# A change to a kernel

A Trainium2 kernel in Tile for eight cores. Each change is traced through the code before it is run; then its result is given, and at the end why.

## The inputs

From the reference program:

~~~python
D_MODEL = 1024
BATCH = 1
SEQ = 4096
DEPTH = 2
N_HEADS = 16
N_KV_HEADS = 4
HEAD_DIM = 64
GROUP = N_HEADS // N_KV_HEADS
ATTN_WIDTH = N_HEADS * HEAD_DIM
KV_WIDTH = N_KV_HEADS * HEAD_DIM
WINDOW = 128
BLOCK = 128
ATTN_IN = 2 * ATTN_WIDTH + 2 * KV_WIDTH
POOL_WIDTH = D_MODEL
POOL_WINDOWS = (2, 4, 8, 16)
N_POOL_GROUPS = len(POOL_WINDOWS)
POOL_GC = POOL_WIDTH // N_POOL_GROUPS
POOL_IN = 2 * POOL_WIDTH
N_MIXERS = 2
N_A = (DEPTH + 1) // 2
N_B = DEPTH // 2
EPS = 1e-6
kernel_name = "hybrid_swa_sink_multiscale_pool"
_drawn_inputs = setup_float32
def setup_float32(seed: int = 0) -> dict:
    key = jax.random.key(0)
    ks = jax.random.split(key, 12)
    out_scale = 1.0 / math.sqrt(2.0 * DEPTH)
    x = jax.random.normal(ks[0], (BATCH, SEQ, D_MODEL), jnp.float32)
    norm_g = 1.0 + 0.05 * jax.random.normal(ks[1], (DEPTH, D_MODEL), jnp.float32)
    attn_w_in = jax.random.normal(ks[2], (N_A, D_MODEL, ATTN_IN), jnp.float32) * D_MODEL ** -0.5
    attn_sinks = 0.5 * jax.random.normal(ks[3], (N_A, N_HEADS), jnp.float32)
    attn_w_out = jax.random.normal(ks[4], (N_A, ATTN_WIDTH, D_MODEL), jnp.float32) * ATTN_WIDTH ** -0.5 * out_scale
    pool_w_in = jax.random.normal(ks[5], (N_B, D_MODEL, POOL_IN), jnp.float32) * D_MODEL ** -0.5
    pool_w_mix = jax.random.normal(ks[6], (N_B, N_POOL_GROUPS, POOL_GC, POOL_GC), jnp.float32) * POOL_GC ** -0.5
    pool_scale = 1.0 + 0.1 * jax.random.normal(ks[7], (N_B, POOL_WIDTH), jnp.float32)
    pool_w_out = jax.random.normal(ks[8], (N_B, POOL_WIDTH, D_MODEL), jnp.float32) * POOL_WIDTH ** -0.5 * out_scale
    final_g = 1.0 + 0.05 * jax.random.normal(ks[9], (D_MODEL,), jnp.float32)
    return {"x": x, "norm_g": norm_g, "attn_w_in": attn_w_in, "attn_sinks": attn_sinks,
            "attn_w_out": attn_w_out, "pool_w_in": pool_w_in, "pool_w_mix": pool_w_mix,
            "pool_scale": pool_scale, "pool_w_out": pool_w_out, "final_g": final_g}
def setup_float32(seed=0):
    import zlib
    import numpy as np
    out = dict(_drawn_inputs(seed))
    spreads = {}
    factors = {'norm_g': 2.839, 'attn_sinks': 31.392}
    for name, (base, spread) in spreads.items():
        noise = np.random.default_rng([zlib.crc32(name.encode()), seed]).standard_normal(out[name].shape)
        drawn = base * np.exp(spread * noise) if base else spread * noise
        out[name] = __import__('jax').numpy.asarray(drawn.astype(out[name].dtype))
    for name, factor in factors.items():
        out[name] = (out[name] * factor).astype(out[name].dtype)
    return out
def setup_inputs():
    return {k: jnp.asarray(v).astype(jnp.bfloat16) for k, v in setup_float32(0).items()}
~~~

## The kernel

This version passes the check below.

~~~python
from contextlib import ExitStack
import ml_dtypes
import numpy as np
import concourse.bass as bass
from concourse import mybir
from concourse.libnrt import get_dma_mask_from_physical, logical_to_physical_core_id
BF = mybir.dt.bfloat16
F32 = mybir.dt.float32
U8 = mybir.dt.uint8
ALU = mybir.AluOpType
ACTF = mybir.ActivationFunctionType
AX = mybir.AxisListType
ENG = mybir.EngineType
EPS = 1e-6
NCORE = 8
TOK = 512
NB = 4
D = 1024
KT = 8
WINDOWS = (2, 4, 8, 16)
HALO = 16
PW = 130
def input_shard_spec():
    return {"x": (None, ("core_a", "core_b", "hbm"), None)}
def _tables():
    bf = ml_dtypes.bfloat16
    ident = np.eye(128, dtype=np.float32).astype(bf)
    qi = np.arange(128)[:, None]
    kj = np.arange(128)[None, :]
    upper = (kj > qi).astype(np.uint8)
    neg = np.zeros((NCORE, 128, 128), np.float32)
    neg[0] = -1e28
    cur = np.zeros((128, 4, 128), np.float32)
    prev = np.zeros((128, 4, 128), np.float32)
    head = np.zeros((128, 4, 128), np.float32)
    t = np.arange(128)
    for g, w in enumerate(WINDOWS):
        lag = t[None, :] - t[:, None]
        inside = (lag >= 0) & (lag < w)
        eye = lag == 0
        cur[:, g] = inside / w - eye
        head[:, g] = inside / np.minimum(t + 1, w)[None, :] - eye
        prev[:, g] = (lag + 128 < w) / w
    band = 0.5 * np.stack([cur, prev], axis=1)
    first = np.broadcast_to(band[None], (NCORE, *band.shape)).copy()
    first[0, :, 0] = 0.5 * head
    first[0, :, 1] = 0.0
    return ident, upper, neg.astype(bf), band.astype(bf).reshape(128, -1), first.astype(bf).reshape(NCORE, 128, -1)
def _rank_of(arm):
    return arm.logical % NCORE
def _route(arm, rank):
    dst = logical_to_physical_core_id(arm.logical - arm.logical % NCORE + rank, arm.node_id_4)
    return dict(
        pid=dst % NCORE,
        routing_id=arm.pa.rid,
        dma_engine_mask=get_dma_mask_from_physical(arm.pa.phys, dst),
    )
def _arrivals(arm, src, dst):
    base = arm.logical - arm.logical % NCORE
    phys = [logical_to_physical_core_id(base + r, arm.node_id_4) for r in (src, dst)]
    return bin(get_dma_mask_from_physical(*phys)).count("1")
def kernel(tc, ins, outs):
    nc = tc.nc
    out = outs[0]
    ident_np, upper_np, neg_np, band_np, first_np = _tables()
    ident_d = nc.inline_tensor(ident_np, name="c_ident")
    upper_d = nc.inline_tensor(upper_np, name="c_upper")
    neg_d = nc.inline_tensor(neg_np, name="c_neg")
    band_d = nc.inline_tensor(band_np, name="c_band")
    first_d = nc.inline_tensor(first_np, name="c_first")
    x_blk = ins["x"].rearrange("o (n p) d -> n p (o d)", p=128)
    w_in = ins["attn_w_in"].rearrange("o (k p) n -> p (o k) n", p=128)
    w_out = ins["attn_w_out"].rearrange("o (k p) n -> p (o k) n", p=128)
    p_in = ins["pool_w_in"].rearrange("o (k p) n -> p (o k) n", p=128)
    p_rows = ins["pool_w_in"].rearrange("o (k p) n -> k p (o n)", p=128)[:, :, 0:D]
    p_mix = ins["pool_w_mix"].rearrange("o g (c p) d -> p (o g) c d", p=128)
    p_out = ins["pool_w_out"].rearrange("o (k p) n -> p (o k) n", p=128)
    out_v = out.rearrange("o (r b p) d -> p b r (o d)", r=NCORE, b=NB)
    top = ExitStack()
    wp = top.enter_context(tc.sbuf_pool(name="persist", bufs=1))
    ident = wp.tile([128, 128], BF, name="ident")
    upper = wp.tile([128, 128], U8, name="upper")
    neg = wp.tile([128, 128], BF, name="neg")
    ones = wp.tile([128, 128], BF, name="ones")
    band = wp.tile([128, 2, 4, 128], BF, name="band")
    first = wp.tile([128, 2, 4, 128], BF, name="first")
    gb = wp.tile([128, 3, D], BF, name="gb")
    sink_b = wp.tile([128, 16], BF, name="sink_b")
    sink_f = wp.tile([128, 4, 2, 2], F32, name="sink_f")
    nhalf = wp.tile([128, 1], F32, name="nhalf")
    x1 = wp.tile([128, NB, D], F32, name="x1")
    wz = wp.tile([128, KT, D], BF, name="wz")
    wum = wp.tile([128, KT, D], BF, name="wum")
    halo = wp.tile([128, D], BF, name="halo")
    stat = top.enter_context(tc.sbuf_pool(name="stat", bufs=4))
    junkp = top.enter_context(tc.sbuf_pool(name="junk", bufs=2))
    hp = top.enter_context(tc.sbuf_pool(name="hp", bufs=2))
    psA = top.enter_context(tc.psum_pool(name="psA", bufs=3))
    psT = top.enter_context(tc.psum_pool(name="psT", bufs=1))
    class Norm:
        def __init__(self, halves, g, dst, evac):
            self.halves, self.g, self.dst, self.evac = halves, g, dst, evac
            self.ss = stat.tile([128, 3], F32, name="ss")
            self.n = len(halves)
        def square(self, i):
            src = self.halves[i]
            junk = junkp.tile([128, D], BF, name="junk")
            nc.scalar.activation(junk[:, 0:src.shape[-1]], src, ACTF.Square, scale=D ** -0.5, accum_out=self.ss[:, i:i + 1])
        def rstd(self):
            ms = stat.tile([128, 1], F32, name="ms")
            ss = self.ss
            if self.n == 3:
                part = stat.tile([128, 1], F32, name="part")
                nc.gpsimd.tensor_scalar(part[:], ss[:, 0:1], ss[:, 1:2], EPS, ALU.add, ALU.add)
                nc.gpsimd.tensor_tensor(ms[:], part[:], self.ss[:, 2:3], ALU.add)
            else:
                other = self.ss[:, 1:2] if self.n == 2 else 0.0
                nc.gpsimd.tensor_scalar(ms[:], self.ss[:, 0:1], other, EPS, ALU.add, ALU.add)
            self.rs = stat.tile([128, 1], F32, name="rs")
            nc.gpsimd.tensor_tensor(self.rs[:], ms[:], nhalf[:], ALU.pow)
        def scale(self):
            self.h = hp.tile([128, D], BF, name="h")
            for i in range(2):
                cols = slice(i * 512, (i + 1) * 512)
                src = self.halves[i] if self.n == 2 else self.halves[0][:, cols]
                nc.vector.scalar_tensor_tensor(self.h[:, cols], src, self.rs[:], self.g[:, cols], ALU.mult, ALU.mult)
        def transpose(self, tr):
            self.tr = tr
            for k in range(KT):
                nc.tensor.transpose(tr[:, k], self.h[:, k * 128:(k + 1) * 128], ident[:])
        def evacuate(self):
            self.evac(self.dst, self.tr)
    nc.gpsimd.memset(nhalf[:], -0.5)
    nc.gpsimd.memset(ones[:], 1.0)
    nc.gpsimd.memset(halo[:], 0.0)
    sched = tc.manual_schedule(engines={ENG.PE, ENG.DVE, ENG.Activation, ENG.Pool})
    sched.__enter__()
    l1 = ExitStack()
    ap = l1.enter_context(tc.sbuf_pool(name="l1", bufs=1))
    ahp = l1.enter_context(tc.sbuf_pool(name="l1h", bufs=2))
    app4 = l1.enter_context(tc.sbuf_pool(name="l1p", bufs=4))
    x = ap.tile([128, NB, D], BF, name="x")
    wo = ap.tile([128, KT, D], BF, name="wo")
    QT = ap.tile([128, KT, TOK], BF, name="QT")
    KTt = ap.tile([128, 4, TOK], BF, name="KTt")
    kv_out = ap.tile([128, 6, 128], BF, name="kv_out")
    kv_in = ap.tile([128, 6, 128], BF, name="kv_in")
    V = ap.tile([128, NB, 256], BF, name="V")
    gate = ap.tile([128, KT, TOK], BF, name="gate")
    GT = ap.tile([128, KT, TOK], BF, name="GT")
    l1w = ExitStack()
    app = l1w.enter_context(tc.sbuf_pool(name="l1w", bufs=1, side="right"))
    hT = app.tile([128, KT, TOK], BF, name="hT")
    wi = app.tile([128, KT, 2560], BF, name="wi")
    wmix = app.tile([128, 4, 2, 256], BF, name="wmix")
    wus = app.tile([128, D], BF, name="wus")
    wusT = app.tile([128, KT, 128], BF, name="wusT")
    wfold = app.tile([128, D], BF, name="wfold")
    scl = app.tile([128, D], BF, name="scl")
    def load_x(p):
        nc.sync.dma_start(out=x[:, p], in_=x_blk[3 - p])
    load_x(0)
    nc.sync.dma_start(out=gb[:, 0], in_=ins["norm_g"][0:1, :].broadcast_to([128, D]))
    load_x(1)
    nc.sync.dma_start(out=ident[:], in_=ident_d[:, :])
    load_x(2)
    nc.sync.dma_start(out=wi[:, :, 1280:1536], in_=w_in[:, :, 1280:1536])
    load_x(3)
    pid = nc.sync.partition_id()
    nc.sync.dma_start(out=wus[:], in_=p_rows[bass.ds(pid, 1)].rearrange("k p n -> p (k n)"))
    nc.sync.dma_start(out=wmix[:], in_=p_mix)
    nc.sync.dma_start(out=scl[:], in_=ins["pool_scale"][0:1, :].broadcast_to([128, D]))
    nc.sync.dma_start(out=wi[:, :, 1024:1280], in_=w_in[:, :, 1024:1280])
    nc.sync.dma_start(out=upper[:], in_=upper_d[:, :])
    nc.sync.dma_start(out=sink_b[:], in_=ins["attn_sinks"][0:1, :].broadcast_to([128, 16]))
    nc.sync.dma_start(out=neg[:], in_=neg_d[bass.ds(pid, 1)].rearrange("n p d -> p (n d)"))
    nc.sync.dma_start(out=wi[:, :, 0:512], in_=w_in[:, :, 0:512])
    nc.sync.dma_start(out=wi[:, :, 512:1024], in_=w_in[:, :, 512:1024])
    nc.sync.dma_start(out=wi[:, :, 1536:2048], in_=w_in[:, :, 1536:2048])
    nc.sync.dma_start(out=wi[:, :, 2048:2560], in_=w_in[:, :, 2048:2560])
    nc.sync.dma_start(out=wo[:], in_=w_out)
    nc.sync.dma_start(out=gb[:, 1], in_=ins["norm_g"][1:2, :].broadcast_to([128, D]))
    nc.sync.dma_start(out=wz[:], in_=p_in[:, :, D:])
    nc.sync.dma_start(out=band[:].rearrange("p a g t -> p (a g t)"), in_=band_d[:, :])
    nc.sync.dma_start(out=first[:].rearrange("p a g t -> p (a g t)"), in_=first_d[bass.ds(pid, 1)].rearrange("n p d -> p (n d)"))
    nc.sync.dma_start(out=gb[:, 2], in_=ins["final_g"].rearrange("(o d) -> o d", o=1).broadcast_to([128, D]))
    def acc_tile():
        return psA.tile([128, 512], F32, name="acc")
    def tr_tile():
        return acc_tile()[:].bitcast(BF).rearrange("p (k t) -> p k t", k=KT)
    def vproj(p):
        acc = acc_tile()
        for k in range(KT):
            nc.tensor.matmul(acc[:, :256], lhsT=hT[:, k, p * 128:(p + 1) * 128], rhs=wi[:, k, 1280:1536], start=k == 0, stop=k == KT - 1)
        nc.vector.tensor_scalar(V[:, p], acc[:, :256], 0.5, None, ALU.mult)
    def kproj(i):
        acc = acc_tile()
        for k in range(KT):
            nc.tensor.matmul(acc[:], lhsT=wi[:, k, 1024 + i * 128:1024 + (i + 1) * 128], rhs=hT[:, k], start=k == 0, stop=k == KT - 1)
        for s in range(2):
            r = slice(s * 64, (s + 1) * 64)
            nc.scalar.copy(KTt[0:64, 2 * i + s], acc[r])
            nc.vector.tensor_copy(KTt[64:128, 2 * i + s], acc[r])
    def qproj(t):
        acc = acc_tile()
        for k in range(KT):
            nc.tensor.matmul(acc[:], lhsT=wi[:, k, t * 128:(t + 1) * 128], rhs=hT[:, k, 0:TOK], start=k == 0, stop=k == KT - 1)
        nc.scalar.mul(QT[:, t], acc[:], 0.125)
    def zproj(kv, half):
        acc = acc_tile()
        cols = slice(half * 256, (half + 1) * 256)
        for j in range(2):
            c = 1536 + (2 * kv + j) * 128
            for k in range(KT):
                nc.tensor.matmul(acc[:, j * 256:(j + 1) * 256], lhsT=wi[:, k, c:c + 128], rhs=hT[:, k, cols], start=k == 0, stop=k == KT - 1)
        def evac():
            th = junkp.tile([128, 512], F32, name="th")
            nc.scalar.activation(th[:], acc[:], ACTF.Tanh, scale=0.5)
            nc.vector.scalar_tensor_tensor(gate[:, 2 * kv:2 * kv + 2, cols], th[:].rearrange("p (j t) -> p j t", j=2), 1.0, acc[:].rearrange("p (j t) -> p j t", j=2), ALU.add, ALU.mult)
        return evac
    upper_b = upper[:].unsqueeze(1).broadcast_to([128, 4, 128])
    trs = psT.tile([128, 2, 4, 128], BF, name="trs")
    class Unit:
        def __init__(self, n):
            self.n, self.p, self.kv = n, n // 4, n % 4
        def scores(self):
            p, kv = self.p, self.kv
            S = psS.tile([128, 2, 2, 256], F32, name="S")
            for j in range(2):
                for s in range(2):
                    r = slice(s * 64, (s + 1) * 64)
                    q = QT[r, 2 * kv + j, p * 128:(p + 1) * 128]
                    if p == 3:
                        nc.tensor.matmul(S[:, s, j, 128:256], lhsT=ones[r], rhs=neg[r], start=True, stop=False)
                        nc.tensor.matmul(S[:, s, j, 128:256], lhsT=q, rhs=kv_in[r, kv], start=False, stop=True)
                        nc.tensor.matmul(S[:, s, j, 0:128], lhsT=q, rhs=KTt[r, kv, 384:512], start=True, stop=True)
                    else:
                        nc.tensor.matmul(S[:, s, j], lhsT=q, rhs=KTt[r, kv, p * 128:p * 128 + 256], start=True, stop=True)
            self.S = S[:].rearrange("p s j k -> p (s j) k")
            nc.vector.copy_predicated(self.S[:, :, 0:128], upper_b, self.S[:, :, 128:256])
            nc.vector.tensor_copy(self.S[:, :, 128:129], sink_f[:, kv].rearrange("p s j -> p (s j)").unsqueeze(2))
            self.nm = stat.tile([128, 4], F32, name="nm")
            nc.vector.tensor_reduce(self.nm[:], self.S[:, :, 0:129], AX.X, ALU.max, negate=True)
        def exp(self):
            self.den = stat.tile([128, 4], F32, name="den")
            self.P = app4.tile([128, 4, PW], BF, name="P")
            for h in range(4):
                nc.scalar.activation(self.P[:, h, 0:129], self.S[:, h, 0:129], ACTF.Exp, bias=self.nm[:, h:h + 1], accum_out=self.den[:, h:h + 1])
        def normalise(self):
            rc = stat.tile([128, 4], F32, name="rc")
            nc.vector.reciprocal(rc[:], self.den[:])
            nc.gpsimd.tensor_tensor(self.P[:, :, 0:128], self.P[:, :, 0:128], rc[:].unsqueeze(2).broadcast_to([128, 4, 128]), ALU.mult)
        def transpose(self):
            tr = trs[:, self.n % 2]
            for h in range(4):
                nc.tensor.transpose(tr[:, h], self.P[:, h, 0:128], ident[:])
            self.tr = tr
        def evacuate(self):
            self.PT = ahp.tile([128, 4, 128], BF, name="PT")
            nc.scalar.copy(self.PT[:], self.tr)
        def mask(self):
            self.Pc = ahp.tile([128, 4, 128], BF, name="Pc")
            self.Pp = ahp.tile([128, 4, 128], BF, name="Pp")
            nc.gpsimd.affine_select(self.Pp[:], self.PT[:], [[0, 4], [-1, 128]], ALU.is_gt, 0.0, base=0, channel_multiplier=1)
            nc.gpsimd.affine_select(self.Pc[:], self.PT[:], [[0, 4], [1, 128]], ALU.is_ge, 0.0, base=0, channel_multiplier=-1)
        def values(self, O):
            p, kv = self.p, self.kv
            for prev in (True, False):
                src = V[:, p + prev] if p + prev < NB else kv_in[:, 4:6].rearrange("p a b -> p (a b)")
                for s in range(2):
                    r = slice(s * 64, (s + 1) * 64)
                    rhs = (self.Pp if prev else self.Pc)[:, 2 * s:2 * s + 2]
                    nc.tensor.matmul(O[r], lhsT=src[:, kv * 64:(kv + 1) * 64], rhs=rhs, start=prev, stop=not prev)
    def pair_values(pair):
        O = acc_tile()
        for i, u in enumerate(pair):
            u.values(O[:, i * 256:(i + 1) * 256])
        def evac():
            u = pair[0]
            cols = slice(u.p * 128, (u.p + 1) * 128)
            chunks = slice(2 * u.kv, 2 * u.kv + 4)
            nc.vector.tensor_tensor(GT[:, chunks, cols], O[:].rearrange("p (j q) -> p j q", j=4), gate[:, chunks, cols], ALU.mult)
        return evac
    def outproj(p, n):
        acc = acc_tile()
        for t in range(8):
            nc.tensor.matmul(acc[:], lhsT=GT[:, t, p * 128:(p + 1) * 128], rhs=wo[:, t, n * 512:(n + 1) * 512], start=t == 0, stop=t == 7)
        return lambda: nc.vector.tensor_tensor(x1[:, 3 - p, n * 512:(n + 1) * 512], acc[:], x[:, p, n * 512:(n + 1) * 512], ALU.add)
    evac_act = lambda dst, src: nc.scalar.copy(dst, src)
    evac_dve = lambda dst, src: nc.vector.tensor_copy(dst, src)
    ps0_cm = ExitStack()
    ps0 = ps0_cm.enter_context(tc.psum_pool(name="ps0", bufs=3, reuse_waits="tile"))
    norms = [Norm([x[:, p]], gb[:, 0], hT[:, :, p * 128:(p + 1) * 128], evac_act if p % 2 else evac_dve) for p in range(NB)]
    def ps0_tile():
        return ps0.tile([128, KT, 128], BF, name="tr0")[:]
    def fold_transposes():
        tr = tr_tile()
        for c in range(KT):
            nc.tensor.transpose(tr[:, c], wus[:, c * 128:(c + 1) * 128], ident[:])
        nc.scalar.copy(wusT[:], tr)
    def fold():
        for half in range(2):
            acc = acc_tile()
            for gg in range(2):
                g = 2 * half + gg
                for c in range(2):
                    nc.tensor.matmul(acc[:, gg * 256:(gg + 1) * 256], lhsT=wusT[:, 2 * g + c], rhs=wmix[:, g, c], start=c == 0, stop=c == 1)
            cols = slice(half * 512, (half + 1) * 512)
            nc.vector.tensor_tensor(wfold[:, cols], acc[:], scl[:, cols], ALU.mult)
    def gather_fold():
        with tc.collective(replica_groups=[list(range(NCORE))], shared_outs=[wum[:]], sems=1) as cc:
            inc = cc.remote_dma_broadcast_einops(wum[:], wfold[:], remote_sem=cc.sems[0], repeat="R p f -> S p R f")
            cc.wait_inc(cc.sems[0], inc, acquire=[wum[:]])
    def pass_on(dst, src, stream):
        with tc.collective(replica_groups=[list(range(NCORE))], shared_outs=[dst], sems=1, stream=stream) as cc:
            for arm in tc.SwitchCoreId([ENG.Pool]):
                rank = _rank_of(arm)
                cc.remote_dma(dst, src, remote_sem=cc.sems[0], **_route(arm, (rank + 1) % NCORE))
                cc.wait_inc(cc.sems[0], _arrivals(arm, (rank + 7) % NCORE, rank), acquire=[dst])
    warm = acc_tile()
    for _ in range(12):
        nc.tensor.matmul(warm[:], lhsT=ones[:], rhs=halo[:, 0:512], start=True, stop=True)
    norms[0].square(0)
    norms[0].rstd()
    norms[0].scale()
    norms[1].square(0)
    norms[1].rstd()
    for p in range(NB):
        norms[p].transpose(ps0_tile())
        if p + 1 < NB:
            norms[p + 1].scale()
        norms[p].evacuate()
        if p + 2 < NB:
            norms[p + 2].square(0)
            norms[p + 2].rstd()
        if p == 1:
            fold_transposes()
        if p:
            vproj(p - 1)
    vproj(NB - 1)
    fold()
    ps0_cm.close()
    psS_cm = ExitStack()
    psS = psS_cm.enter_context(tc.psum_pool(name="psS", bufs=2, reuse_waits="tile"))
    kproj(0)
    kproj(1)
    nc.gpsimd.tensor_copy(kv_out[:, 4:6].rearrange("p a b -> p (a b)"), V[:, 0])
    nc.gpsimd.tensor_copy(kv_out[:, 0:4], KTt[:, :, 0:128])
    nc.vector.tensor_copy(sink_f[:].rearrange("p kv s j -> p kv j s"), sink_b[:].rearrange("p (kv j s) -> p kv j s", kv=4, j=2))
    l2 = ExitStack()
    st = {}
    def open_l2():
        l1w.close()
        bp = l2.enter_context(tc.sbuf_pool(name="l2a", bufs=1, side="right", reuse_waits="tile"))
        st["h2T"] = bp.tile([128, KT, TOK], BF, name="h2T")
        st["gate2"] = bp.tile([128, KT, TOK], BF, name="gate2")
        st["wpout"] = bp.tile([128, KT, D], BF, name="wpout")
        nc.sync.dma_start(out=st["wpout"][:], in_=p_out)
        st["v"] = bp.tile([128, NB, D], BF, name="v")
    def vproj2(b, n):
        acc = acc_tile()
        for k in range(KT):
            nc.tensor.matmul(acc[:], lhsT=st["h2T"][:, k, b * 128:(b + 1) * 128], rhs=wum[:, k, n * 512:(n + 1) * 512], start=k == 0, stop=k == KT - 1)
        def evac():
            nc.scalar.copy(st["v"][:, b, n * 512:(n + 1) * 512], acc[:])
        return evac
    def zproj2(b, half):
        acc = acc_tile()
        toks = slice(b * 128, (b + 1) * 128)
        for j in range(4):
            c = (4 * half + j) * 128
            for k in range(KT):
                nc.tensor.matmul(acc[:, j * 128:(j + 1) * 128], lhsT=wz[:, k, c:c + 128], rhs=st["h2T"][:, k, toks], start=k == 0, stop=k == KT - 1)
        def evac():
            th = junkp.tile([128, 512], F32, name="th")
            nc.scalar.activation(th[:], acc[:], ACTF.Tanh, scale=0.5)
            nc.vector.scalar_tensor_tensor(st["gate2"][:, 4 * half:4 * half + 4, toks], th[:].rearrange("p (j t) -> p j t", j=4), 1.0, acc[:].rearrange("p (j t) -> p j t", j=4), ALU.add, ALU.mult)
        return evac
    def exchange():
        pass_on(halo[128 - HALO:128], st["v"][128 - HALO:128, 3], "halo")
    n2 = {}
    def out_block(p, n):
        b = 3 - p
        add = outproj(p, n)
        def evac():
            add()
            if n == 0:
                n2[b] = Norm([x1[:, b, 0:512], x1[:, b, 512:D]], gb[:, 1], None, evac_dve)
            return lambda: n2[b].square(n)
        return evac
    def h2_transpose(b):
        n2[b].dst = st["h2T"][:, :, b * 128:(b + 1) * 128]
        n2[b].transpose(tr_tile())
        return n2[b].evacuate
    units = [Unit(n) for n in range(16)]
    plan = {
        0: [(zproj, 0, 0), (gather_fold,), (zproj, 1, 0)],
        1: [(zproj, 2, 0), (pass_on, kv_in[:], kv_out[:], "kv"), (zproj, 3, 0)],
        2: [(zproj, 0, 1), (zproj, 1, 1)],
        3: [(out_block, 0, 0), (out_block, 0, 1)],
        4: [(zproj, 2, 1), (zproj, 3, 1)],
        5: [(out_block, 1, 0), (open_l2,), (out_block, 1, 1), (h2_transpose, 3)],
        6: [(vproj2, 3, 0), (vproj2, 3, 1), (zproj2, 3, 0)],
        7: [(zproj2, 3, 1), (exchange,), (out_block, 2, 0), (h2_transpose, 2), (out_block, 2, 1)],
        8: [(vproj2, 2, 0), (vproj2, 2, 1)],
    }
    def run(step, *args):
        after = step(*args)
        while after:
            after = after()
    rstds = {4: 3, 6: 2, 8: 1}
    scales = {5: 3, 7: 2}
    for t in range(4):
        qproj(t)
    for u in units[0:2]:
        u.scores()
    for u in units[0:2]:
        u.exp()
    for t in range(4, 8):
        qproj(t)
    for u in units[0:2]:
        u.normalise()
    held = None
    for m in range(9):
        ahead, here, behind = units[2 * m + 2:2 * m + 4], units[2 * m:2 * m + 2], units[2 * m - 2:2 * m] if m else []
        for u in ahead:
            u.scores()
        after = held() if held else None
        held = None
        if m in scales:
            n2[scales[m]].scale()
        for u in here:
            u.transpose()
        lead, *rest = plan[m]
        evac = lead[0](*lead[1:])
        if behind:
            gated = pair_values(behind)
        for u in ahead[:1]:
            u.exp()
        if after:
            after()
        for u in ahead[:1]:
            u.normalise()
        after = evac()
        for u in ahead[1:]:
            u.exp()
        for u in here:
            u.evacuate()
        if behind:
            gated()
        for u in ahead[1:]:
            u.normalise()
        for u in here:
            u.mask()
        if after:
            after()
        if m in rstds:
            n2[rstds[m]].rstd()
        for step in rest[:-1]:
            run(*step)
        held = rest[-1][0](*rest[-1][1:])
        if m == 5:
            held = held()
    n2[1].scale()
    held()
    psS_cm.close()
    psB = l2.enter_context(tc.psum_pool(name="psB", bufs=4, reuse_waits="tile"))
    def acc_tile():
        return psB.tile([128, 512], F32, name="accb")
    run(out_block, 3, 0)
    run(out_block, 3, 1)
    run(h2_transpose, 1)
    l1.close()
    cp = l2.enter_context(tc.sbuf_pool(name="l2b", bufs=1, reuse_waits="tile"))
    gate2, v, wpout = st["gate2"], st["v"], st["wpout"]
    y = cp.tile([128, NB, D], BF, name="y")
    recv = cp.tile([128, NB, NCORE - 1, D], BF, name="recv")
    mT = [cp.tile([128, KT, 128], BF, name=f"mT{i}") for i in range(2)]
    def mix(b, halves=(0, 1)):
        table = band if b else first
        before = v[:, b - 1] if b else halo[:]
        for half in halves:
            acc = acc_tile()
            for j in range(4):
                c = 4 * half + j
                cols = slice(c * 128, (c + 1) * 128)
                nc.tensor.matmul(acc[:, j * 128:(j + 1) * 128], lhsT=before[:, cols], rhs=table[:, 1, c // 2], start=True, stop=False)
                nc.tensor.matmul(acc[:, j * 128:(j + 1) * 128], lhsT=v[:, b, cols], rhs=table[:, 0, c // 2], start=False, stop=True)
            part = slice(4 * half, 4 * half + 4)
            toks = slice(b * 128, (b + 1) * 128)
            nc.vector.tensor_tensor(mT[b % 2][:, part], acc[:].rearrange("p (j t) -> p j t", j=4), gate2[:, part, toks], ALU.mult)
    n3 = {}
    def final(b):
        spans = [(0, 512), (512, 512)] if b else [(0, 512), (512, 256), (768, 256)]
        accs = [acc_tile() for _ in spans]
        for part in range(2):
            for acc, (lo, w) in zip(accs, spans):
                for k in range(4 * part, 4 * part + 4):
                    nc.tensor.matmul(acc[:, 0:w], lhsT=mT[b % 2][:, k], rhs=wpout[:, k, lo:lo + w], start=k == 0, stop=k == KT - 1)
        n3[b] = Norm([x1[:, b, lo:lo + w] for lo, w in spans], gb[:, 2], None, None)
        for i, (acc, (lo, w)) in enumerate(zip(accs, spans)):
            cols = slice(lo, lo + w)
            nc.vector.tensor_tensor(x1[:, b, cols], acc[:, 0:w], x1[:, b, cols], ALU.add)
            n3[b].square(i)
    def gained(b):
        for n in range(2):
            cols = slice(n * 512, (n + 1) * 512)
            nc.vector.tensor_tensor(x1[:, b, cols], x1[:, b, cols], gb[:, 2, cols], ALU.mult)
    def scaled(b, parts):
        w = D // parts
        for n in range(parts):
            cols = slice(n * w, (n + 1) * w)
            nc.vector.tensor_scalar(y[:, b, cols], x1[:, b, cols], n3[b].rs[:], None, ALU.mult)
    def result(b, parts=2):
        w = D // parts
        for n in range(parts):
            cols = slice(n * w, (n + 1) * w)
            nc.vector.scalar_tensor_tensor(y[:, b, cols], x1[:, b, cols], n3[b].rs[:], gb[:, 2, cols], ALU.mult, ALU.mult)
    with tc.collective(replica_groups=[list(range(NCORE))], shared_outs=[recv[:]], sems=10, stream="ship") as cc:
        def ship(b, parts=1):
            n = D // parts
            for arm in tc.SwitchCoreId([ENG.Pool, ENG.SP]):
                rank = _rank_of(arm)
                if not rank:
                    if b == 3:
                        cc.wait_entry_barrier(synchronizes=[recv[:]])
                    nc.sync.dma_start(out=out_v[:, b, 0], in_=y[:, b])
                for h in range(parts):
                    cols = slice(h * n, (h + 1) * n)
                    sem = cc.sems[{3: 0, 2: 1, 1: 2, 0: 6}[b] + h]
                    if rank:
                        cc.remote_dma(recv[:, b, rank - 1, cols], y[:, b, cols], remote_sem=sem, **_route(arm, 0))
                    else:
                        cc.wait_inc(sem, sum(_arrivals(arm, r, 0) for r in range(1, NCORE)), acquire=[recv[:, b, :, cols]])
                        nc.sync.dma_start(out=out_v[:, b, 1:NCORE, cols], in_=recv[:, b, :, cols])
        mix(3)
        n2[0].rstd()
        run(vproj2, 1, 0)
        n2[0].scale()
        run(vproj2, 1, 1)
        run(h2_transpose, 0)
        final(3)
        run(zproj2, 2, 0)
        n3[3].rstd()
        result(3)
        ship(3)
        run(zproj2, 2, 1)
        run(vproj2, 0, 0)
        mix(2)
        run(vproj2, 0, 1)
        final(2)
        run(zproj2, 1, 0)
        n3[2].rstd()
        result(2)
        ship(2)
        run(zproj2, 1, 1)
        mix(1, [0])
        run(zproj2, 0, 0)
        mix(1, [1])
        final(1)
        mix(0, [0])
        n3[1].rstd()
        result(1, 4)
        ship(1, 4)
        run(zproj2, 0, 1)
        mix(0, [1])
        final(0)
        gained(0)
        n3[0].rstd()
        scaled(0, 4)
        ship(0, 4)
    sched.__exit__(None, None, None)
    l2.close()
    top.close()
~~~

## The check

Each version is built for the chip and then run in the instruction-level simulator with its race detector on. The run must end, and the outputs must be finite and agree with the reference within bounds. A version can fail by a data race, a semaphore race, a deadlock, NaN or inf, wrong values, a read of memory that it has not written, or a refusal by the build. The simulator fills memory that was never written with NaN and refuses most reads of bytes that still belong to an earlier tile. Tile gives a tile its slot at its first write; tiles of one tag take their slots in the order in which the code first writes them, while other ready work may be reordered; a deadlock over slots is found when the kernel is built.

## Change 1, to the kernel above

~~~diff
--- before.py
+++ after.py
@@ -20,6 +20,8 @@
 WINDOWS = (2, 4, 8, 16)
 HALO = 16
 PW = 130
+KW = 1024
+KVW = KW + 576
 def input_shard_spec():
     return {"x": (None, ("core_a", "core_b", "hbm"), None)}
 def _tables():
@@ -97,33 +99,38 @@
     hp = top.enter_context(tc.sbuf_pool(name="hp", bufs=2))
     psA = top.enter_context(tc.psum_pool(name="psA", bufs=3))
     psT = top.enter_context(tc.psum_pool(name="psT", bufs=1))
+    def dve_square(junk, src, total):
+        nc.vector.tensor_tensor_reduce(junk, src, src, 1.0 / D, 0.0, ALU.mult, ALU.add, total)
     class Norm:
         def __init__(self, halves, g, dst, evac):
             self.halves, self.g, self.dst, self.evac = halves, g, dst, evac
             self.ss = stat.tile([128, 3], F32, name="ss")
             self.n = len(halves)
+            self.sums = 0
         def square(self, i):
             src = self.halves[i]
             junk = junkp.tile([128, D], BF, name="junk")
             nc.scalar.activation(junk[:, 0:src.shape[-1]], src, ACTF.Square, scale=D ** -0.5, accum_out=self.ss[:, i:i + 1])
+            self.sums += 1
+        def square_split(self):
+            src = self.halves[0]
+            junk = junkp.tile([128, D], BF, name="junk")
+            nc.scalar.activation(junk[:, 0:512], src[:, 0:512], ACTF.Square, scale=D ** -0.5, accum_out=self.ss[:, 0:1])
+            dve_square(junk[:, 512:D], src[:, 512:D], self.ss[:, 1:2])
+            self.sums = 2
         def rstd(self):
             ms = stat.tile([128, 1], F32, name="ms")
-            ss = self.ss
-            if self.n == 3:
-                part = stat.tile([128, 1], F32, name="part")
-                nc.gpsimd.tensor_scalar(part[:], ss[:, 0:1], ss[:, 1:2], EPS, ALU.add, ALU.add)
-                nc.gpsimd.tensor_tensor(ms[:], part[:], self.ss[:, 2:3], ALU.add)
-            else:
-                other = self.ss[:, 1:2] if self.n == 2 else 0.0
-                nc.gpsimd.tensor_scalar(ms[:], self.ss[:, 0:1], other, EPS, ALU.add, ALU.add)
+            other = self.ss[:, 1:2] if self.sums == 2 else 0.0
+            nc.gpsimd.tensor_scalar(ms[:], self.ss[:, 0:1], other, EPS, ALU.add, ALU.add)
             self.rs = stat.tile([128, 1], F32, name="rs")
             nc.gpsimd.tensor_tensor(self.rs[:], ms[:], nhalf[:], ALU.pow)
-        def scale(self):
+        def scale(self, engines=None):
             self.h = hp.tile([128, D], BF, name="h")
             for i in range(2):
                 cols = slice(i * 512, (i + 1) * 512)
                 src = self.halves[i] if self.n == 2 else self.halves[0][:, cols]
-                nc.vector.scalar_tensor_tensor(self.h[:, cols], src, self.rs[:], self.g[:, cols], ALU.mult, ALU.mult)
+                engine = engines[i] if engines else nc.vector
+                engine.scalar_tensor_tensor(self.h[:, cols], src, self.rs[:], self.g[:, cols], ALU.mult, ALU.mult)
         def transpose(self, tr):
             self.tr = tr
             for k in range(KT):
@@ -142,10 +149,7 @@
     x = ap.tile([128, NB, D], BF, name="x")
     wo = ap.tile([128, KT, D], BF, name="wo")
     QT = ap.tile([128, KT, TOK], BF, name="QT")
-    KTt = ap.tile([128, 4, TOK], BF, name="KTt")
-    kv_out = ap.tile([128, 6, 128], BF, name="kv_out")
-    kv_in = ap.tile([128, 6, 128], BF, name="kv_in")
-    V = ap.tile([128, NB, 256], BF, name="V")
+    KV = ap.tile([128, NB + 1, KVW], BF, name="KV")
     gate = ap.tile([128, KT, TOK], BF, name="gate")
     GT = ap.tile([128, KT, TOK], BF, name="GT")
     l1w = ExitStack()
@@ -160,8 +164,8 @@
     def load_x(p):
         nc.sync.dma_start(out=x[:, p], in_=x_blk[3 - p])
     load_x(0)
+    load_x(1)
     nc.sync.dma_start(out=gb[:, 0], in_=ins["norm_g"][0:1, :].broadcast_to([128, D]))
-    load_x(1)
     nc.sync.dma_start(out=ident[:], in_=ident_d[:, :])
     load_x(2)
     nc.sync.dma_start(out=wi[:, :, 1280:1536], in_=w_in[:, :, 1280:1536])
@@ -169,8 +173,8 @@
     pid = nc.sync.partition_id()
     nc.sync.dma_start(out=wus[:], in_=p_rows[bass.ds(pid, 1)].rearrange("k p n -> p (k n)"))
     nc.sync.dma_start(out=wmix[:], in_=p_mix)
+    nc.sync.dma_start(out=wi[:, :, 1024:1280], in_=w_in[:, :, 1024:1280])
     nc.sync.dma_start(out=scl[:], in_=ins["pool_scale"][0:1, :].broadcast_to([128, D]))
-    nc.sync.dma_start(out=wi[:, :, 1024:1280], in_=w_in[:, :, 1024:1280])
     nc.sync.dma_start(out=upper[:], in_=upper_d[:, :])
     nc.sync.dma_start(out=sink_b[:], in_=ins["attn_sinks"][0:1, :].broadcast_to([128, 16]))
     nc.sync.dma_start(out=neg[:], in_=neg_d[bass.ds(pid, 1)].rearrange("n p d -> p (n d)"))
@@ -192,15 +196,18 @@
         acc = acc_tile()
         for k in range(KT):
             nc.tensor.matmul(acc[:, :256], lhsT=hT[:, k, p * 128:(p + 1) * 128], rhs=wi[:, k, 1280:1536], start=k == 0, stop=k == KT - 1)
-        nc.vector.tensor_scalar(V[:, p], acc[:, :256], 0.5, None, ALU.mult)
+        V = KV[:, p, KW + 64:KVW].rearrange("p (a b) -> p a b", b=128)[:, :, 0:64]
+        nc.vector.tensor_scalar(V, acc[:, :256].rearrange("p (a b) -> p a b", b=64), 0.5, None, ALU.mult)
     def kproj(i):
         acc = acc_tile()
         for k in range(KT):
             nc.tensor.matmul(acc[:], lhsT=wi[:, k, 1024 + i * 128:1024 + (i + 1) * 128], rhs=hT[:, k], start=k == 0, stop=k == KT - 1)
         for s in range(2):
             r = slice(s * 64, (s + 1) * 64)
-            nc.scalar.copy(KTt[0:64, 2 * i + s], acc[r])
-            nc.vector.tensor_copy(KTt[64:128, 2 * i + s], acc[r])
+            c = (2 * i + s) * 256
+            src = acc[r].rearrange("p (n t) -> p n t", n=NB)
+            nc.scalar.copy(KV[0:64, 0:NB, c:c + 128], src)
+            nc.vector.tensor_copy(KV[64:128, 0:NB, c + 128:c + 256], src)
     def qproj(t):
         acc = acc_tile()
         for k in range(KT):
@@ -227,15 +234,15 @@
             p, kv = self.p, self.kv
             S = psS.tile([128, 2, 2, 256], F32, name="S")
             for j in range(2):
+                q = QT[:, 2 * kv + j, p * 128:(p + 1) * 128]
                 for s in range(2):
-                    r = slice(s * 64, (s + 1) * 64)
-                    q = QT[r, 2 * kv + j, p * 128:(p + 1) * 128]
+                    c = kv * 256 + s * 128
                     if p == 3:
-                        nc.tensor.matmul(S[:, s, j, 128:256], lhsT=ones[r], rhs=neg[r], start=True, stop=False)
-                        nc.tensor.matmul(S[:, s, j, 128:256], lhsT=q, rhs=kv_in[r, kv], start=False, stop=True)
-                        nc.tensor.matmul(S[:, s, j, 0:128], lhsT=q, rhs=KTt[r, kv, 384:512], start=True, stop=True)
+                        nc.tensor.matmul(S[:, s, j, 128:256], lhsT=ones[:], rhs=neg[:], start=True, stop=False)
+                        nc.tensor.matmul(S[:, s, j, 128:256], lhsT=q, rhs=KV[:, p + 1, c:c + 128], start=False, stop=True)
+                        nc.tensor.matmul(S[:, s, j, 0:128], lhsT=q, rhs=KV[:, p, c:c + 128], start=True, stop=True)
                     else:
-                        nc.tensor.matmul(S[:, s, j], lhsT=q, rhs=KTt[r, kv, p * 128:p * 128 + 256], start=True, stop=True)
+                        nc.tensor.matmul(S[:, s, j], lhsT=q, rhs=KV[:, p:p + 2, c:c + 128], start=True, stop=True)
             self.S = S[:].rearrange("p s j k -> p (s j) k")
             nc.vector.copy_predicated(self.S[:, :, 0:128], upper_b, self.S[:, :, 128:256])
             nc.vector.tensor_copy(self.S[:, :, 128:129], sink_f[:, kv].rearrange("p s j -> p (s j)").unsqueeze(2))
@@ -266,11 +273,10 @@
         def values(self, O):
             p, kv = self.p, self.kv
             for prev in (True, False):
-                src = V[:, p + prev] if p + prev < NB else kv_in[:, 4:6].rearrange("p a b -> p (a b)")
                 for s in range(2):
-                    r = slice(s * 64, (s + 1) * 64)
+                    c = KW + 128 * kv + 64 * (1 - s)
                     rhs = (self.Pp if prev else self.Pc)[:, 2 * s:2 * s + 2]
-                    nc.tensor.matmul(O[r], lhsT=src[:, kv * 64:(kv + 1) * 64], rhs=rhs, start=prev, stop=not prev)
+                    nc.tensor.matmul(O, lhsT=KV[:, p + prev, c:c + 128], rhs=rhs, start=prev and s == 0, stop=not prev and s == 1)
     def pair_values(pair):
         O = acc_tile()
         for i, u in enumerate(pair):
@@ -290,7 +296,7 @@
     evac_dve = lambda dst, src: nc.vector.tensor_copy(dst, src)
     ps0_cm = ExitStack()
     ps0 = ps0_cm.enter_context(tc.psum_pool(name="ps0", bufs=3, reuse_waits="tile"))
-    norms = [Norm([x[:, p]], gb[:, 0], hT[:, :, p * 128:(p + 1) * 128], evac_act if p % 2 else evac_dve) for p in range(NB)]
+    norms = [Norm([x[:, p]], gb[:, 0], hT[:, :, p * 128:(p + 1) * 128], evac_dve if p % 2 else evac_act) for p in range(NB)]
     def ps0_tile():
         return ps0.tile([128, KT, 128], BF, name="tr0")[:]
     def fold_transposes():
@@ -317,35 +323,43 @@
                 rank = _rank_of(arm)
                 cc.remote_dma(dst, src, remote_sem=cc.sems[0], **_route(arm, (rank + 1) % NCORE))
                 cc.wait_inc(cc.sems[0], _arrivals(arm, (rank + 7) % NCORE, rank), acquire=[dst])
+    rows = KV[:, 0:NB, 0:KW].rearrange("p n (k s t) -> p n k s t", s=2, t=128)
+    nc.vector.memset(rows[64:128, :, :, 0], 0.0)
+    nc.vector.memset(rows[0:64, :, :, 1], 0.0)
+    nc.vector.memset(KV[:, 0:NB, KW:KW + 64], 0.0)
+    nc.vector.memset(KV[:, 0:NB, KW + 64:KVW].rearrange("p n (a b) -> p n a b", b=128)[:, :, :, 64:128], 0.0)
     warm = acc_tile()
-    for _ in range(12):
+    for _ in range(10):
         nc.tensor.matmul(warm[:], lhsT=ones[:], rhs=halo[:, 0:512], start=True, stop=True)
-    norms[0].square(0)
+    norms[0].square_split()
     norms[0].rstd()
     norms[0].scale()
     norms[1].square(0)
     norms[1].rstd()
-    for p in range(NB):
-        norms[p].transpose(ps0_tile())
-        if p + 1 < NB:
-            norms[p + 1].scale()
-        norms[p].evacuate()
-        if p + 2 < NB:
-            norms[p + 2].square(0)
-            norms[p + 2].rstd()
-        if p == 1:
-            fold_transposes()
-        if p:
-            vproj(p - 1)
-    vproj(NB - 1)
-    fold()
+    norms[0].transpose(ps0_tile())
+    norms[1].scale()
+    norms[2].square(0)
+    norms[0].evacuate()
+    norms[2].rstd()
+    norms[1].transpose(ps0_tile())
+    norms[2].scale([nc.vector, nc.gpsimd])
+    norms[1].evacuate()
+    vproj(0)
+    norms[3].square(0)
+    norms[3].rstd()
+    norms[2].transpose(ps0_tile())
+    norms[2].evacuate()
+    norms[3].scale([nc.vector, nc.gpsimd])
+    vproj(1)
+    vproj(2)
+    norms[3].transpose(ps0_tile())
+    norms[3].evacuate()
+    fold_transposes()
     ps0_cm.close()
     psS_cm = ExitStack()
     psS = psS_cm.enter_context(tc.psum_pool(name="psS", bufs=2, reuse_waits="tile"))
     kproj(0)
     kproj(1)
-    nc.gpsimd.tensor_copy(kv_out[:, 4:6].rearrange("p a b -> p (a b)"), V[:, 0])
-    nc.gpsimd.tensor_copy(kv_out[:, 0:4], KTt[:, :, 0:128])
     nc.vector.tensor_copy(sink_f[:].rearrange("p kv s j -> p kv j s"), sink_b[:].rearrange("p (kv j s) -> p kv j s", kv=4, j=2))
     l2 = ExitStack()
     st = {}
@@ -395,7 +409,7 @@
     units = [Unit(n) for n in range(16)]
     plan = {
         0: [(zproj, 0, 0), (gather_fold,), (zproj, 1, 0)],
-        1: [(zproj, 2, 0), (pass_on, kv_in[:], kv_out[:], "kv"), (zproj, 3, 0)],
+        1: [(zproj, 2, 0), (pass_on, KV[:, NB], KV[:, 0], "kv"), (zproj, 3, 0)],
         2: [(zproj, 0, 1), (zproj, 1, 1)],
         3: [(out_block, 0, 0), (out_block, 0, 1)],
         4: [(zproj, 2, 1), (zproj, 3, 1)],
@@ -412,12 +426,14 @@
     scales = {5: 3, 7: 2}
     for t in range(4):
         qproj(t)
+    vproj(NB - 1)
     for u in units[0:2]:
         u.scores()
     for u in units[0:2]:
         u.exp()
     for t in range(4, 8):
         qproj(t)
+    fold()
     for u in units[0:2]:
         u.normalise()
     held = None
@@ -484,33 +500,39 @@
             for j in range(4):
                 c = 4 * half + j
                 cols = slice(c * 128, (c + 1) * 128)
-                nc.tensor.matmul(acc[:, j * 128:(j + 1) * 128], lhsT=before[:, cols], rhs=table[:, 1, c // 2], start=True, stop=False)
-                nc.tensor.matmul(acc[:, j * 128:(j + 1) * 128], lhsT=v[:, b, cols], rhs=table[:, 0, c // 2], start=False, stop=True)
+                nc.tensor.matmul(acc[:, j * 128:(j + 1) * 128], lhsT=v[:, b, cols], rhs=table[:, 0, c // 2], start=True, stop=False)
+                nc.tensor.matmul(acc[:, j * 128:j * 128 + HALO], lhsT=before[:, cols], rhs=table[:, 1, c // 2, 0:HALO], start=False, stop=True)
             part = slice(4 * half, 4 * half + 4)
             toks = slice(b * 128, (b + 1) * 128)
             nc.vector.tensor_tensor(mT[b % 2][:, part], acc[:].rearrange("p (j t) -> p j t", j=4), gate2[:, part, toks], ALU.mult)
     n3 = {}
     def final(b):
-        spans = [(0, 512), (512, 512)] if b else [(0, 512), (512, 256), (768, 256)]
+        spans = [(0, 512), (512, 512)] if b else [(0, 512), (512, 320), (832, 192)]
         accs = [acc_tile() for _ in spans]
-        for part in range(2):
-            for acc, (lo, w) in zip(accs, spans):
-                for k in range(4 * part, 4 * part + 4):
-                    nc.tensor.matmul(acc[:, 0:w], lhsT=mT[b % 2][:, k], rhs=wpout[:, k, lo:lo + w], start=k == 0, stop=k == KT - 1)
+        order = [(part, i) for part in range(2) for i in range(len(spans))]
+        for part, i in order:
+            lo, w = spans[i]
+            for k in range(4 * part, 4 * part + 4):
+                nc.tensor.matmul(accs[i][:, 0:w], lhsT=mT[b % 2][:, k], rhs=wpout[:, k, lo:lo + w], start=k == 0, stop=k == KT - 1)
         n3[b] = Norm([x1[:, b, lo:lo + w] for lo, w in spans], gb[:, 2], None, None)
         for i, (acc, (lo, w)) in enumerate(zip(accs, spans)):
             cols = slice(lo, lo + w)
             nc.vector.tensor_tensor(x1[:, b, cols], acc[:, 0:w], x1[:, b, cols], ALU.add)
-            n3[b].square(i)
-    def gained(b):
-        for n in range(2):
-            cols = slice(n * 512, (n + 1) * 512)
-            nc.vector.tensor_tensor(x1[:, b, cols], x1[:, b, cols], gb[:, 2, cols], ALU.mult)
-    def scaled(b, parts):
-        w = D // parts
-        for n in range(parts):
-            cols = slice(n * w, (n + 1) * w)
-            nc.vector.tensor_scalar(y[:, b, cols], x1[:, b, cols], n3[b].rs[:], None, ALU.mult)
+            if i < 2:
+                n3[b].square(i)
+    def root_table():
+        warm = stat.tile([128, 1], F32, name="rs")
+        nc.scalar.activation(warm[:], nhalf[:], ACTF.Sqrt, scale=-1.0)
+    def last_rstd():
+        n = n3[0]
+        junk = junkp.tile([128, D], BF, name="junk")
+        dve_square(junk[:, 0:192], n.halves[2], n.ss[:, 2:3])
+        part = stat.tile([128, 1], F32, name="part")
+        nc.vector.tensor_scalar(part[:], n.ss[:, 0:1], n.ss[:, 2:3], EPS, ALU.add, ALU.add)
+        root = stat.tile([128, 1], F32, name="ms")
+        nc.scalar.activation(root[:], n.ss[:, 1:2], ACTF.Sqrt, bias=part[:])
+        n.rs = stat.tile([128, 1], F32, name="rs")
+        nc.vector.reciprocal(n.rs[:], root[:])
     def result(b, parts=2):
         w = D // parts
         for n in range(parts):
@@ -564,10 +586,10 @@
         ship(1, 4)
         run(zproj2, 0, 1)
         mix(0, [1])
+        root_table()
         final(0)
-        gained(0)
-        n3[0].rstd()
-        scaled(0, 4)
+        last_rstd()
+        result(0, 4)
         ship(0, 4)
     sched.__exit__(None, None, None)
     l2.close()
~~~

### Trace

1. Hunks in order.
- New `KW = 1024`, `KVW = 1600`.
- `dve_square`; `Norm` counts `sums`, gains `square_split`, an `engines` argument in `scale`, and loses the three-part branch of `rstd`.
- `KTt`, `kv_out`, `kv_in`, `V` become one `KV [128, 5, 1600]`.
- Loads reordered on the sync queue.
- `vproj`, `kproj`, `scores`, `values` use KV with zero padding and full 128-row contractions.
- Norm evacuation engines swapped; four memsets; ten warm matmuls; prologue unrolled; `vproj(3)` and `fold()` moved; copies into `kv_out` removed; `pass_on` takes `KV[:, NB]` and `KV[:, 0]`.
- `mix` puts the current block first and the previous one over 16 columns.
- `final(0)` spans 512, 320, 192; `root_table` and `last_rstd` replace `gained`, `rstd`, `scaled`.

2. Does SBUF hold it? Sums are per partition, rounded to 32 bytes.
- persist: 256+128+256+256+2048+2048+6144+32+64+32+16384+16384+16384+2048 = 62464.
- stat: seven tags (ss, ms, part, rs, nm, den, rc) × 4 × 32 = 896. junk and th: 8192. hp: 4096. Subtotal 75648.
- l1: x 8192, wo 16384, QT 8192, KV 16000, gate 8192, GT 8192 = 65152; l1h 6144; P 1056 × 4 = 4224. Subtotal 75520.
- l1w: 8192+40960+4096+4×2048 = 61440.
- Total 212608. The Trainium skill's SBUF page gives 224 KiB less 16 KiB of descriptor scratch, about 208 KiB or 212992. The remainder is a few hundred bytes. It fits, though a small reservation not visible here would matter.
- Later, l2a takes 40960 on the right, and l2b 69632 after l1 has closed: both smaller than what they replace.

3. Layout of K. `kproj(i)`, s: c = (2i+s)·256, so kv = 2i+s sits at kv·256. Rows 0:64 go to the first 128 columns and rows 64:128 to the second, in slots 0..3. `rows[64:128, :, :, 0]` and `rows[0:64, :, :, 1]` zero the opposite halves. `scores` reads c = kv·256 + s·128 over 128 rows: for s=0 only Q rows 0:64 meet nonzero K, for s=1 only rows 64:128. For p=0, `KV[:, 0:2, c:c+128]` yields 256 columns, current then previous; p=2 reads slots 2 and 3; p=3 reads slot 3 and slot 4. Every byte of slots 0..3 used has a writer.

4. Does the doubled mask overflow? `ones[:]` times `neg[:]` now sums 128 × -1e28 = -1.28e30 on core 0, finite in fp32; after the maximum is subtracted the exponential is 0. Column 128 is replaced by the sink before the reduction. Values are unaffected.

5. Layout of V. `KV[:, p, 1088:1600]` splits into four groups of 128: V in the first 64, zeros in the last 64; columns 1024:1088 are zero. kv=0, s=0: c=1088 gives [V, 0]; s=1: c=1024 gives [0, V]. kv=3, s=0: c=1472, ending at 1600, in bounds. Four matmuls accumulate into all 128 rows: start only on the first (prev, s=0), stop on the last. The pair's second unit starts in the same bank, clearing bits after the first unit's columns were complete. Under the zero-region rule of the Trainium skill's PSUM page that clears bits, not data, so O is right.

6. Is slot 4 complete and ordered? `pass_on` sends all 1600 columns of slot 0: K from both `kproj` calls, V from `vproj(0)`, and zeros from the memsets, all earlier in the code and tracked on KV. `cc.wait_inc(..., acquire=[dst])` covers `KV[:, NB]`, read first by scores of unit 12 at m=5, well after m=1. No other writer touches slot 4, and source and destination slices are disjoint.

7. Could `sums` be wrong when `rstd` is traced? norms[0] has 2 from the split; norms[1..3] have 1, so other is 0.0. n2[3]: `square(0)` in m=3, `square(1)` through `held` in m=4 before `n2[3].rstd()`. n2[2]: 0 at m=5's lead, 1 in its rest, rstd at m=6. n2[1]: 0 at m=7, 1 from held at m=8, ahead of `rstds[8]`. n2[0] and n3[1..3] each have 2. Every case reads only written columns.

8. Prologue engines.
- PE: T0, T1, vproj0, T2, vproj1, vproj2, T3, fold transposes.
- DVE: memsets, split square, scale0, scale1, evac0 is ACT's, scale2a, evac1, V0, scale3a, V1, V2, evac3.
- Pool: rstd2, scale2b, rstd3, scale3b.
- scale3 needs square3, which ACT issues before evac2; h3 needs h1's slot, freed by T1. T3 reuses the first of three ps0 slots, emptied by evac0. acc: warm, V0, V1, V2, fold-transpose rotates over three slots with each evacuation ahead. No cycle forms.
- The Pool `scalar_tensor_tensor` reads x, rs and gb, all SBUF, and writes SBUF, so the no-PSUM rule holds; the Trainium skill does not say whether that exact form is refused there.

9. Moved `vproj(3)` and `fold`. V slot 3 is first needed by values of p=2, much later. `fold` reads wusT, copied earlier by ACT, and writes wfold before `gather_fold` at m=0. qproj 4..7 wait for ACT after the exps, which wait for scores already issued on PE and for the DVE steps in `scores` after them. PSUM with psS is 3+1+4 = 8 banks.

10. `mix`: is a column dropped? `prev` is nonzero where col − row + 128 < w ≤ 16, so col ≤ 14, inside `0:HALO`. The first matmul starts all 128 columns, so their bits are set and the second adds on 0:16. The next j's start clears bits only after this group is finished. The missing stop on columns 16:128 does nothing on the hardware, since last_mm acts as 0x0 by the same PSUM page.

11. `last_rstd`: ss0 and ss1 come from ACT, ss2 from `dve_square` over 192 columns with scale 1/1024, matching D**-0.5 squared. part = ss0+ss2+EPS; root = sqrt(ss1+part); the reciprocal follows. `result(0, 4)` multiplies by `gb[:, 2]`, which replaces `gained`. The warm tile takes sqrt of +0.5; it is rs number 12, in the slot of n2[0].rs, whose scale is finished, and n3[0].rs takes n3[3]'s slot after `result(3)`. junk's third use waits on the first square only. `dve_square` has both SBUF inputs at one address, so no cross-quadrant pair; its F32 total is not a low-precision sum.

12. Forecast. No ordering gap, unwritten read or wrong index emerged. The riskiest new access is the full-row read of `KV[:, p + 1]` for p=3, closed by `pass_on` sending the whole zero-padded slot and by `acquire=[dst]`. Residual risk lies with the build: a few hundred bytes of space, and the new Pool and reduce instructions. A pass is expected.

Verdict before the run: it passes the check (chance of passing: 80 in 100).

### Result

The version was refused by the build.

~~~text
ValueError: I-251: Engine Pool is invalid for TensorScalarPtr instruction. Must be DVE. A scalar_tensor_tensor runs only on the Vector engine (DVE), and the compiler refuses the program. Use nc.vector.scalar_tensor_tensor
~~~

## Trying a fix

The message says that a `scalar_tensor_tensor` was given to the Pool engine; it is built as a TensorScalarPtr instruction, and in this form only DVE may run it. `norms[2].scale([nc.vector, nc.gpsimd])` and `norms[3].scale([nc.vector, nc.gpsimd])` bring it about: for i = 1 the changed line `engine.scalar_tensor_tensor(...)` calls it on `nc.gpsimd`. Before the change this line always named `nc.vector`. A repair has to give Pool the product of `src`, `g` and `rs` by instructions it runs, so that the half stays off DVE. Pool already multiplies by a broadcast column with `tensor_tensor` in `normalise`. Mending the branch in `scale` cures both callers. An fp32 intermediate avoids an added bf16 rounding, and the `th` slots in `junkp` already exist. No other printed line calls `scalar_tensor_tensor` on Pool.

~~~diff
--- before.py
+++ after.py
@@ -130,6 +130,10 @@
                 cols = slice(i * 512, (i + 1) * 512)
                 src = self.halves[i] if self.n == 2 else self.halves[0][:, cols]
-                engine = engines[i] if engines else nc.vector
-                engine.scalar_tensor_tensor(self.h[:, cols], src, self.rs[:], self.g[:, cols], ALU.mult, ALU.mult)
+                if engines and engines[i] is not nc.vector:
+                    th = junkp.tile([128, 512], F32, name="th")
+                    engines[i].tensor_tensor(th[:], src, self.g[:, cols], ALU.mult)
+                    engines[i].tensor_tensor(self.h[:, cols], th[:], self.rs[:].broadcast_to([128, 512]), ALU.mult)
+                else:
+                    nc.vector.scalar_tensor_tensor(self.h[:, cols], src, self.rs[:], self.g[:, cols], ALU.mult, ALU.mult)
         def transpose(self, tr):
             self.tr = tr
~~~

Pool now receives only `tensor_tensor` products over SBUF operands, so the refused form is gone. The two early `th` tiles fill the tag's two existing slots and add no bytes; the first `zproj` evacuation takes a slot that Pool has long finished with. Both products precede the transposes that read `h`. What remains is a fault the refusal hid, such as the few hundred spare bytes or the race detector's view of KV. A pass is likely. Chance of passing: 82 in 100.

The patched version passed the check.

The run confirms that the refusal is gone and that the two Pool products pass the check; the patched version was not run on a chip. The patch cures the fault and keeps the split between DVE and Pool. It gives up the single fused instruction: Pool issues two per half and borrows the `th` slots. Naming only `nc.vector` in the two calls would also mend it, but would lose the split.

## Why change 1 failed

The deciding rule comes from the build: the fused `scalar_tensor_tensor` belongs to the Vector engine alone, wherever its operands lie. Before the change `scale` had no `engines` argument, so nothing could route the call to Pool. The separate Pool forms were already part of the passing kernel.

On a chip. The build refuses this version, so no program exists and nothing reaches a chip.

The trace in hindsight. Step 8 reached the line but did not settle it. It checked that the operands of the Pool `scalar_tensor_tensor` are all in SBUF. It left open whether Pool takes that form, and step 12 kept this as residual risk under a forecast of a pass; that forecast proved false. The hint was in the code: every earlier `scalar_tensor_tensor` is on `nc.vector`, while the compute calls on `nc.gpsimd` are only `tensor_scalar`, `tensor_tensor`, `tensor_copy`, `memset` and `affine_select`. This was the first use on Pool.

Step 8's Pool list is also incomplete: `norms[0].rstd()` and `norms[1].rstd()` run on Pool ahead of rstd2. No conclusion of the trace rests on that. The `rs` count of step 11 holds: four for norms, four for n2 and three for n3[1..3] make the warm tile number 12, in the slot of number 8, which is n2[0]'s. The patched version passed, so the few hundred spare bytes and the new accesses to `KV` did not hide a second fault that the check finds.

To carry over. When a change moves an instruction to another engine, check that this engine accepts that instruction, besides checking its operands' memory. A form never before issued on Pool, such as `scalar_tensor_tensor`, deserves to weigh heavily in the forecast.
